# A change to a kernel

A Trainium2 kernel in raw Bass. Each change is traced through the code before it is run; then its result is given, and at the end why.

## The inputs

From the reference program:

~~~python
D_MODEL = 1024
BATCH = 1
SEQ = 1024
DEPTH = 2
CTX_LEN = 256
GRID_W = 64
WIN_HEADS = 8
WIN_KV_HEADS = 2
WIN_GROUP = WIN_HEADS // WIN_KV_HEADS
WIN_HEAD_DIM = 64
WINDOW = 128
BAND_BLOCK = 128
MLA_HEADS = 8
MLA_Q_RANK = 384
MLA_KV_RANK = 256
MLA_NOPE_DIM = 64
MLA_ROPE_DIM = 32
MLA_V_DIM = 64
QUERY_BLOCK = 128
N_EXPERTS = 16
CAPACITY_FACTOR = 2
EXPERT_FF = 1024
ROPE_THETA = 10000.0
LN_EPS = 1e-5
RMS_EPS = 1e-6
NEG_INF = -1e30
ALPHA = (2 * DEPTH) ** 0.25
BETA = (8 * DEPTH) ** -0.25
N_BRANCH = 2
WIN_Q_W = WIN_HEADS * WIN_HEAD_DIM
WIN_KV_W = WIN_KV_HEADS * WIN_HEAD_DIM
MLA_OUT_W = MLA_HEADS * MLA_V_DIM
WIN_SCALE = WIN_HEAD_DIM ** -0.5
MLA_SCALE = (MLA_NOPE_DIM + MLA_ROPE_DIM) ** -0.5
KEY_SIZES = [WIN_KV_W, WIN_KV_W, MLA_KV_RANK, MLA_ROPE_DIM]
QUERY_SIZES = [WIN_Q_W, MLA_Q_RANK, N_BRANCH * D_MODEL]
KEY_COLS = sum(KEY_SIZES)
IN_COLS = KEY_COLS + sum(QUERY_SIZES)
kernel_name = "hybrid_dit_gqa_mla_ecmoe"
_drawn_inputs = setup_inputs
def setup_inputs(seed: int = 0) -> dict:
    key = jax.random.key(seed)
    ks = jax.random.split(key, 24)
    f32 = jnp.float32
    L, D = DEPTH, D_MODEL
    def nrm(k, shape, scale):
        return jax.random.normal(k, shape, f32) * scale
    def gain(k, shape):
        return 1.0 + 0.02 * jax.random.normal(k, shape, f32)
    return {
        "x": nrm(ks[0], (BATCH, SEQ, D), 1.0),
        "c": nrm(ks[1], (BATCH, D), 1.0),
        "ctx": nrm(ks[2], (BATCH, CTX_LEN, D), 1.0),
        "c_ctx": nrm(ks[3], (D,), 1.0),
        "w_ada": nrm(ks[4], (L, D, 6 * D), 0.5 * D ** -0.5),
        "b_ada": nrm(ks[5], (L, 6 * D), 0.02),
        "w_in": nrm(ks[6], (L, D, IN_COLS), D ** -0.5),
        "attn_sink": nrm(ks[7], (L, WIN_HEADS), 0.5),
        "mla_q_norm": gain(ks[8], (L, MLA_Q_RANK)),
        "mla_kv_norm": gain(ks[9], (L, MLA_KV_RANK)),
        "w_uq": nrm(ks[10], (L, MLA_Q_RANK, MLA_HEADS * (MLA_NOPE_DIM + MLA_ROPE_DIM)), MLA_Q_RANK ** -0.5),
        "w_ukv": nrm(ks[11], (L, MLA_KV_RANK, MLA_HEADS * (MLA_NOPE_DIM + MLA_V_DIM)), MLA_KV_RANK ** -0.5),
        "w_oa": nrm(ks[12], (L, WIN_Q_W, D), WIN_Q_W ** -0.5),
        "w_ob": nrm(ks[13], (L, MLA_OUT_W, D), MLA_OUT_W ** -0.5),
        "w_out": nrm(ks[14], (L, D, D), BETA * D ** -0.5),
        "ln1_g": gain(ks[15], (L, D)),
        "ln1_b": nrm(ks[16], (L, D), 0.02),
        "w_router": nrm(ks[17], (L, D, N_EXPERTS), D ** -0.5),
        "w_exp_gate": nrm(ks[18], (L, N_EXPERTS, D, EXPERT_FF), D ** -0.5),
        "w_exp_up": nrm(ks[19], (L, N_EXPERTS, D, EXPERT_FF), D ** -0.5),
        "w_exp_down": nrm(ks[20], (L, N_EXPERTS, EXPERT_FF, D), BETA * EXPERT_FF ** -0.5),
        "ln2_g": gain(ks[21], (L, D)),
        "ln2_b": nrm(ks[22], (L, D), 0.02),
    }
def setup_inputs(seed=0):
    import zlib
    import numpy as np
    out = dict(_drawn_inputs(seed))
    spreads = {}
    factors = {'ctx': 8.0,
     'c_ctx': 4.205,
     'b_ada': 8.0,
     'attn_sink': 64.0,
     'mla_q_norm': 8.0,
     'mla_kv_norm': 8.0,
     'w_uq': 8.0,
     'w_oa': 2.807,
     'w_ob': 2.815}
    for name, (base, spread) in spreads.items():
        noise = np.random.default_rng([zlib.crc32(name.encode()), seed]).standard_normal(out[name].shape)
        drawn = base * np.exp(spread * noise) if base else spread * noise
        out[name] = __import__('jax').numpy.asarray(drawn.astype(out[name].dtype))
    for name, factor in factors.items():
        out[name] = (out[name] * factor).astype(out[name].dtype)
    return out
~~~

## The kernel

This version passes the check below. Parts that the changes do not touch are left out, as marked.

~~~python
from contextlib import ExitStack
import concourse.bass as bass
import numpy as np
from concourse import mybir
F32 = mybir.dt.float32
U32 = mybir.dt.uint32
ALU = mybir.AluOpType
ACT = mybir.ActivationFunctionType
AX = mybir.AxisListType
P = 128
D = 1024
KD = D // P
CTX, SEQ = 256, 1024
TOK = CTX + SEQ
TC, TT = CTX // P, TOK // P
DEPTH = 2
GRID_W = 64
WH, WKV, WD = 8, 2, 64
# ... lines 19 to 21 left out
E, FF = 16, 1024
CAP_L, CAP_C = 2 * SEQ // E, 2 * CTX // E
THETA = 10000.0
LN_EPS, RMS_EPS, NEG = 1e-5, 1e-6, -1e30
ALPHA = float((2 * DEPTH) ** 0.25)
# ... lines 27 to 30 left out
def ds(i, n):
    return slice(i, i + n) if isinstance(i, int) else bass.ds(i, n)
class Sems:
    def __init__(self, sems, before=None):
        self.sems, self.before = sems, before or {}
    def __getitem__(self, name):
        return self.sems[name]
    def __call__(self, name, n):
        return self.sems[name], n + self.before.get(name, 0)
# ... lines 40 to 46 stand in the diff
    n |= {k: 2 * TT for k in "xT ukv uq tK tQ kT_cp qM_cp".split()}
# ... lines 48 to 54 stand in the diff
    n |= {k: 16 * E * g for k in "gat sc".split()}
    n |= {k: 8 * E for k in "au sil act yt".split()}
    n |= {k: 4 * E for k in "yc_a yc_d".split()}
    n |= {k: 2 * E for k in "xgT bk ylat".split()}
    n["yctx"] = 2 * E * ctx
    return n
def build(nc, a, out):
    with ExitStack() as ctx:
        def dram(name, shape):
            return nc.dram_tensor(name, shape, F32, kind="Internal").ap()
        mod_d = dram("mod_rows", (DEPTH, 96, P))
# ... lines 66 to 69 left out
        z_d = dram("moe_sum", (TOK, D))
# ... lines 71 to 73 left out
        PS = ctx.enter_context(nc.psum_tensor("PS", [P, 8, 512], F32))
# ... lines 75 to 82 left out
        ident = at(0, P)
        modT = at(128, DEPTH, 2, 6, KD)
        silc = at(320, 2, KD)
        gcol = at(336, DEPTH, 5)
        epsc = at(346, 2)
        sinks = at(352, DEPTH, 2, WH)
        stat = at(384, 96)
        ones1 = at(480, 2)
        R = 512
        RING, SLOT = 12, KD * 256
        O = R + RING * SLOT
# ... lines 94 to 97 left out
        mrow = at(O + 18600, DEPTH, P)
# ... lines 99 to 102 left out
        xb = at(R + 16896, D)
# ... lines 104 to 141 left out
        zs = at(O + 6144, D)
# ... lines 143 to 146 left out
        afft = at(O + 22816, TT, E)
# ... lines 148 to 159 left out
        xgc = at(O + 11264, D)
        xgT = at(O + 12288, KD, 160)
        actT = at(O + 13568, KD, 160)
        yT = at(O + 14848, KD, 160)
# ... lines 164 to 168 left out
        z2 = at(O + 19584, 2, D)
        o2 = at(O + 21632, 2, D)
        gb2 = at(O + 23680, 2, D)
        TL = [list(range(TT)), list(range(TC, TT))]
        NT = [len(t) for t in TL]
        NPAIR = [n // 2 for n in NT]
# ... lines 175 to 179 left out
        G = Sems(sems("const_in cond_in cT silc ada_in0 ada_in1 ada rowc mod_st0 mod_st1 modr_in modT modT_cp mod1 bars".split()))
        counts = layer_counts(TT, NCH[0], 32 + 4 * 80, 1)
        own = sems(counts)
        L = [Sems(own), Sems(own, counts)]
        block = ctx.enter_context(nc.Block())
        def x_rows(l, t):
            if l:
                return xs_d[ds(t * P, P), :]
            if isinstance(t, int) and t < TC:
                return a["ctx"][0, t * P:(t + 1) * P, :]
            return a["x"][0, ds((t - TC) * P, P), :]
        def tiles(eng, body, first=0):
# ... lines 192 to 221 left out
        def peeled(eng, n, body):
            body(0)
            with eng.Fori(1, n) as i:
                body(i)
        def with_first(eng, body):
            body(0, False)
            body(1, False)
            with eng.Fori(2, E - 1) as e:
# ... lines 230 to 232 left out
        def _(sp):
            def ld(dst, src, sem):
                sp.dma_start(dst, src).then_inc(sem, 16)
            ld(ident, a["ident"], G["const_in"])
            ld(crow[0:8, :], a["c"].rearrange("b (k p) -> (b k) p", p=P), G["cond_in"])
            ld(crow[8:16, :], a["c_ctx"].rearrange("(k p) -> k p", p=P), G["cond_in"])
            for l in range(DEPTH):
# ... lines 240 to 243 left out
            def proj_weights(l):
                w = a["w_in"][l].rearrange("(k p) n -> p k n", p=P)
                parts = []
                for j in range(4):
                    for g in range(2):
                        c0 = C_QA + (g * 4 + j) * WD
                        parts.append((w_pj[:, :, (2 * j + g) * WD:(2 * j + g + 1) * WD], w[:, :, c0:c0 + WD]))
                parts.append((w_pj[:, :, 512:1024], w[:, :, C_KA:C_KR]))
                parts.append((w_pj[:, :, 1024:1408], w[:, :, C_CQ:C_G]))
                parts.append((w_pj[:, :, 1408:1440], w[:, :, C_KR:C_QA]))
                parts.append((w_uq, a["w_uq"][l].rearrange("(k p) n -> p k n", p=P)))
                parts.append((w_ukv, a["w_ukv"][l].rearrange("(k p) n -> p k n", p=P)))
                return parts
            def ada_chunk(l, i):
                for u in range(2):
                    j = l * 12 + i * 2 + u
                    if not isinstance(j, int) or j >= 2:
                        sp.wait_ge(G["ada"], j - 1)
                    cols = ds((i * 2 + u) * 512, 512)
                    ld(adaw[l][:, u], a["w_ada"][l].rearrange("(k p) n -> p k n", p=P)[:, :, cols], G[f"ada_in{u}"])
                    ld(adab[l][0:1, u, :], a["b_ada"][l:l + 1, cols], G[f"ada_in{u}"])
            def ada_weights(l):
                w = proj_weights(0)
                for i in range(6):
                    ada_chunk(l, i)
                    for dst, src in w[i * len(w) // 6:(i + 1) * len(w) // 6]:
                        ld(dst, src, L[0]["wp_in"])
                ld(xb, x_rows(0, 0), L[0]["x_in"])
            def ada_rows(l):
                sp.wait_ge(G["mod_st0"], 16 * 6 * (l + 1))
                sp.wait_ge(G["mod_st1"], 16 * 6 * (l + 1))
                ld(mrow[0:96, l, :], mod_d[l], G["modr_in"])
            ada_weights(0)
            for l in range(DEPTH):
                s = L[l]
                if l:
                    sp.wait_ge(*L[l - 1]("au", 8 * E))
                    for dst, src in proj_weights(l):
                        ld(dst, src, s["wp_in"])
                    sp.wait_ge(*L[l - 1]("sc", 32 * E))
                ld(tabs, a["rope"].rearrange("(t p) n -> p t n", p=P), s["wp_in"])
                if l == 0:
                    ada_rows(0)
                w = a["w_in"][l].rearrange("(k p) n -> p k n", p=P)
                def keep_x(t):
                    sp.wait_ge(*L[0]("g2", t + 1))
                    ld(xs_d[ds(t * P, P), :], xb, L[0]["out_st"])
                if l:
                    keep_x(0)
                def step(t, n, last):
                    sp.wait_ge(*s("h_a", t + 1))
                    sp.wait_ge(*s("h_d", t + 1))
                    ld(hT_d[:, :, ds(t * P, P)], hts, s["h_st"])
                    if not last and l == 0:
                        sp.wait_ge(*s("xT", 2 * t + 2))
                        ld(xb, x_rows(l, t + 1), s["x_in"])
                    if not last and l:
                        keep_x(t + 1)
                    sp.wait_ge(*s("qW_cp", t + 1))
                    ld(qW_d[ds(t, 1)].rearrange("o p n -> (o p) n"), qWs.rearrange("p a b -> p (a b)"), s["qW_st"])
                    sp.wait_ge(*s("qM_cp", 2 * t + 2))
                    ld(qM_d[ds(t, 1)].rearrange("o p n -> (o p) n"), qMs[0:MQ].rearrange("p a b -> p (a b)"), s["qM_st"])
                tiles(sp, step)
                def q_tile(t0, u):
                    ld(qMt[0:MQ, u].rearrange("p a b -> p (a b)"), qM_d[ds(t0 + u, 1)].rearrange("o p n -> (o p) n"), s[f"q_in{u}"])
                    ld(qWt[:, u].rearrange("p a b -> p (a b)"), qW_d[ds(t0 + u, 1)].rearrange("o p n -> (o p) n"), s[f"q_in{u}"])
                sp.wait_ge(*s("h_st", 16 * TT))
                if l:
                    sp.wait_ge(*L[0]("out_st", 16 * TT))
                for u in range(2):
                    q_tile(TL[l][0], u)
                for u in range(2):
                    ld(mask[:, u, :], a["wmask"], s["m_in"])
                sp.wait_ge(*s("qM_st", 16 * TT))
                sp.wait_ge(*s("qW_st", 16 * TT))
                sp.wait_ge(*s("m_in", 32))
                def pair(p, t0, lp):
                    for u in range(2):
                        if not (isinstance(p, int) and p == 0):
                            sp.wait_ge(*s("sM", p * 16 - 8 + 8 * u))
                            sp.wait_ge(*s("sW", p * 16 - 8 + 8 * u))
                            sp.wait_ge(*s("mxW", p * 16 - 8 + 8 * u))
# ... lines 326 to 333 left out
                def weights(i):
                    for u in range(2):
                        f = i * 2 + u
                        if not isinstance(i, int):
                            sp.wait_ge(*s("g", (f - 1) * NCH[l]))
# ... lines 339 to 344 left out
                sp.wait_ge(*s("pv", 32 * NPAIR[l]))
# ... lines 346 to 349 left out
                ld(w_o, a["w_out"][l].rearrange("(k p) n -> p k n", p=P), s["wo_in"])
                def ring_load(e, c):
                    if c < 8:
                        src, blk = a["w_exp_up" if c % 2 else "w_exp_gate"][l], c // 2
                    else:
                        src, blk = a["w_exp_down"][l], c - 8
                    v = src[ds(e, 1)].rearrange("o (k p) n -> p (o k) n", p=P)
                    ld(ring[:, c], v[:, :, blk * 256:(blk + 1) * 256], s[f"ring{c // 2 if c < 8 else c - 4}"])
                sp.wait_ge(*s("mrg", 8 * NCH[l]))
                ld(gb1[:, 0, :], a["ln1_g"][l:l + 1, :].to_broadcast([P, D]), s["lnc_in"])
                ld(gb1[:, 1, :], a["ln1_b"][l:l + 1, :].to_broadcast([P, D]), s["lnc_in"])
                for v in range(2):
                    ld(m2b[:, v, :], mod_bc(l, v, 2), s["lnc_in"])
                ld(wrt, a["w_router"][l].rearrange("(k p) e -> p k e", p=P), s["lnc_in"])
                for v in range(2):
                    ld(m5b[:, v, :], mod_bc(l, v, 5), s["m5_in"])
                ld(xr, x_rows(l, TL[l][0]), s["xr_in"])
                def step1(t, n, last):
                    n = t - TL[l][0]
                    if not last:
                        sp.wait_ge(*s("zs", n + 1))
                        ld(xr, x_rows(l, t + 1), s["xr_in"])
                    sp.wait_ge(*s("x1", n + 1))
                    ld(x1_d[ds(t * P, P), :], x1t, s["x1_st"])
                    sp.wait_ge(*s("z_set", n + 1))
                    ld(z_d[ds(t * P, P), :], zs, s["z_st"])
# ... lines 376 to 378 left out
                if l == 0:
                    ada_chunk(1, 0)
                tiles(sp, step1, TL[l][0])
                if l == 0:
                    with sp.Fori(1, 6) as i:
                        ada_chunk(1, i)
                    ada_rows(1)
                    sp.wait_ge(G["ada"], 24)
                sp.wait_ge(*s("y", NT[l]))
                for c in range(ahead, RING):
                    ring_load(0, c)
                def experts(e):
                    for c in range(RING):
                        if c < 8:
                            sp.wait_ge(*s("au", (e - 1) * 8 + (c // 2) * 2 + 2))
                        else:
                            sp.wait_ge(*s("yt", (e - 1) * 8 + (c - 8) * 2 + 2))
# ... lines 396 to 401 stand in the diff
                n = len(pairs_)
                for i, (lt, rh) in enumerate(pairs_):
                    m = pe.matmul(o, lt, rh, start=start and i == 0, stop=stop and i == n - 1)
                return m
            def tr(o, i):
                return pe.transpose(o, i, ident)
            pe.wait_ge(G["const_in"], 16 * 7)
            pe.wait_ge(G["cond_in"], 32)
            pe.matmul(PS[:, 7, 0:16], crow[0:16, :], ident[0:16, 0:16], start=True, stop=True).then_inc(G["cT"], 1)
            pe.wait_ge(G["silc"], 2)
            def ada_products(l, between=None):
# ... lines 413 to 421 left out
                with pe.Fori(1, 4) as i:
# ... lines 423 to 425 left out
                with pe.Fori(4, 6) as i:
                    chunk(i)
                pe.wait_ge(G["modr_in"], 16 * (l + 1))
                pe.matmul(PS[:, 3, 0:96], mrow[0:96, l, :], ident[0:96, 0:96], start=True, stop=True).then_inc(G["modT"], 1)
            ada_products(0)
            for l in range(DEPTH):
                s = L[l]
                def x_transposes(t):
                    if l:
                        pe.wait_ge(*L[0]("g2", t + 1))
                    else:
                        pe.wait_ge(*s("x_in", (t + 1) * 16))
                    for c in range(2):
                        for k in range(4):
                            m = tr(PS[:, 4 + c, k * P:(k + 1) * P], xb[:, (c * 4 + k) * P:(c * 4 + k + 1) * P])
# ... lines 441 to 444 left out
                pe.wait_ge(*s("wp_in", 16 * 14))
                def step(t, n, last):
# ... lines 447 to 456 left out
                    if kv_only:
                        pe.nop(nofuse=True).then_inc(s["p0"], 1)
# ... lines 459 to 485 left out
                    tr(PS[:, 1, 0:P], rW[:, 8:10, :]).then_inc(s["tW"], 1)
# ... lines 487 to 538 left out
                def pair(p, t0, lp, lp_next):
# ... lines 540 to 542 left out
                    def transposes(j, k, c):
# ... lines 544 to 555 left out
                        m.then_inc(s["tr"], 1)
# ... lines 557 to 599 left out
                def merge_block(i, u):
                    f = i * 2 + u
                    for ci, (c0, cn) in enumerate(CH[l]):
# ... lines 603 to 608 left out
                        if isinstance(q, int) and q == 0:
                            pe.wait_ge(*s("fcp", 4 * NPAIR[l]))
# ... lines 611 to 626 left out
                pe.wait_ge(*s("wo_in", 16))
                def y_half(t, c):
                    n = t - TL[l][0]
                    pe.wait_ge(*s("mst", 2 * n + c + 1))
                    if c == 0 and not (isinstance(n, int) and n == 0):
                        pe.wait_ge(*s("y_used", n))
# ... lines 633 to 635 left out
                    m.then_inc(s["y" if c else "y_mid"], 1)
                def x1_transposes(t):
                    n = t - TL[l][0]
                    pe.wait_ge(*s("x1", n + 1))
                    if not (isinstance(n, int) and n == 0):
                        pe.wait_ge(*s("h2a", n))
                        pe.wait_ge(*s("h2d", n))
                    for c in range(2):
                        for k in range(4):
                            m = tr(PS[:, 2 + c, k * P:(k + 1) * P], x1t[:, (c * 4 + k) * P:(c * 4 + k + 1) * P])
                        m.then_inc(s["x1T"], 1)
                def router(t):
                    n = t - TL[l][0]
                    if isinstance(n, int) and n == 0:
                        pe.wait_ge(*s("lnc_in", 16 * 5))
                    pe.wait_ge(*s("h2a", n + 1))
                    pe.wait_ge(*s("h2d", n + 1))
                    if not (isinstance(n, int) and n == 0):
                        pe.wait_ge(*s("rt_cp", n))
                    mms(PS[:, 4, 0:E], [(h2t[:, k, :], wrt[:, k, :]) for k in range(KD)]).then_inc(s["rt"], 1)
                def y_step(t):
                    y_half(t, 0)
                    if not isinstance(t, int) or t - TL[l][0] >= 2:
                        router(t - 2)
                    y_half(t, 1)
                    if not isinstance(t, int) or t - TL[l][0] >= 1:
                        x1_transposes(t - 1)
                for t in range(TL[l][0], TC + 2):
                    y_step(t)
                with pe.Fori(TC + 2, TT) as t:
                    y_step(t)
                router(TT - 2)
                x1_transposes(TT - 1)
# ... lines 669 to 675 stand in the diff
                    pe.matmul(PS[:, 2, 0:E], idxf[0:E, :], ident[0:E, 0:E], start=True, stop=True)
                    m = pe.matmul(PS[:, 2, E:2 * E], vals[0:E, :], ident[0:E, 0:E], start=True, stop=True)
                    if l == 0:
                        pe.matmul(PS[0:CAP_C, 2, 2 * E:3 * E], idcf[0:E, :], ident[0:E, 0:E], start=True, stop=True)
                        m = pe.matmul(PS[0:CAP_C, 2, 3 * E:4 * E], valc[0:E, :], ident[0:E, 0:E], start=True, stop=True)
                    m.then_inc(s["sel"], 1)
                if l + 1 < DEPTH:
                    pe.wait_ge(*s("y_used", NT[l]))
                    pe.wait_ge(*s("h2d", NT[l]))
# ... lines 685 to 688 left out
                def xg_transposes(e):
                    pe.wait_ge(*s("gat", (e + 1) * 16 * (2 - l)))
                    if l == 0 and not (isinstance(e, int) and e <= 1):
                        pe.wait_ge(*s("ylat", 2 * (e - 1)))
                        pe.wait_ge(*s("yctx", 2 * (e - 1)))
                    for c in range(2):
                        for k in range(4):
                            m = tr(PS[:, c, k * P:(k + 1) * P], xg[:, (c * 4 + k) * P:(c * 4 + k + 1) * P])
                        if l or c == 0:
# ... lines 698 to 704 stand in the diff
                    pe.wait_ge(*s("yc_d", e * 4 + 4))
                    for r in range(2):
# ... lines 707 to 713 stand in the diff
                    pe.wait_ge(*s("xa", e + 1))
                    pe.wait_ge(*s("xd", e + 1))
                    for f in range(KD):
                        if f % 2 == 0:
                            pe.wait_ge(*s(f"ring{f // 2}", (e + 1) * 32))
                        if not (first and f < 2):
                            pe.wait_ge(*s("act", e * 8 + f - 1))
                        for h in range(2):
                            m = mms(PS[:, 3 + f % 2, h * N:(h + 1) * N],
# ... lines 723 to 749 left out
        def _(act):
# ... lines 751 to 765 left out
            for l in range(DEPTH):
# ... lines 767 to 777 left out
                def norm_x(t):
                    q = L[0]
                    act.wait_ge(*q("st2", t + 1))
                    A(stat[:, 24:25], stat[:, 27:28], ACT.Sqrt, bias=epsc[:, 0:1]).then_inc(q["sq2"], 1)
                    act.wait_ge(*q("rs2", t + 1))
                    A(o2[:, 0, :], z2[:, 0, :], ACT.Identity, scale=stat[:, 12:13], bias=stat[:, 13:14]).then_inc(q["n2"], 1)
# ... lines 784 to 788 left out
                def step(t, n, last):
# ... lines 790 to 793 left out
                    act.drain()
                    act.wait_ge(*s("p2", t + 1))
                    A(junk[:, 0:QR], PS[:, 2, 0:QR], ACT.Square, accum_out=stat[:, 1:2])
                    act.drain()
# ... lines 798 to 810 left out
                    for i, g in enumerate((1, 0)):
# ... lines 812 to 814 left out
                        src = PS[:, 5 + g, :].rearrange("p (h c) -> p h c", h=4)
# ... lines 816 to 822 left out
                    for i, g in enumerate((1, 0)):
                        act.wait_ge(*s("tK", 2 * t + i + 1))
                        A(kT[0:MQ, g * 4:(g + 1) * 4, ds(t * P, P)], PS[0:MQ, 5 + g, :].rearrange("p (h c) -> p h c", h=4), ACT.Copy).then_inc(s["kT_cp"], 1)
                tiles(act, step)
                def pair(p, t0, lp, lp_next, leading=False):
# ... lines 828 to 830 left out
                    def expo(j, k):
# ... lines 832 to 834 left out
                        if k == 0:
                            nk = TOK if wide else CTX
                            if j or not start:
                                act.wait_ge(*s("tr", ch0 + (chunk_count(j - 1, 1, full) if j else 0)))
# ... lines 839 to 844 left out
                    def copy_chunk(j, k, c):
                        nkt = ((10, 5)[k]) if full else 2
                        a0, a1 = c * 4, min(c * 4 + 4, nkt)
                        act.wait_ge(*s("tr", ch0 + chunk_count(j, k, full) + c + 1))
                        A((PTM, PTW)[k][:, a0:a1, :].rearrange("p a b -> p (a b)"), PS[:, 5, 0:(a1 - a0) * P], ACT.Copy).then_inc(s["pt"], 1)
                    def turn(u):
                        for kk in range(2):
                            act.wait_ge(*s("fT", (p * 2 + u) * 2 + kk + 1))
                            A((obT, oaT)[kk][:, :, ds((t0 + u) * P, P)], PS[:, 5, :].rearrange("p (a b) -> p a b", a=4), ACT.Copy).then_inc(s["fcp"], 1)
# ... lines 854 to 857 left out
                    for j in range(16):
# ... lines 859 to 867 left out
                        if j in (7, 15):
                            act.wait_ge(*s("es", p * 2 + j // 8 + 1))
                            A(stat[:, 16:24], stat[:, 8:16], ACT.Exp).then_inc(s["tot"], 1)
# ... lines 871 to 887 left out
                def ln_a(t):
                    n = t - TL[l][0]
                    act.wait_ge(*s("lnv", n + 1))
                    A(stat[:, 7:8], stat[:, 9:10], ACT.Sqrt, bias=epsc[:, 0:1]).then_inc(s["lnr"], 1)
                    act.wait_ge(*s("lnb", n + 1))
                    A(xn, zt, ACT.Identity, scale=stat[:, 10:11], bias=stat[:, 11:12]).then_inc(s["lnn"], 1)
                    act.wait_ge(*s("x1", n + 1))
                    if not (isinstance(n, int) and n == 0):
                        act.wait_ge(*s("z_st", 16 * n))
                    A(zs, x1t, ACT.Copy, scale=ALPHA).then_inc(s["z_set"], 1)
                def tr_a(t):
# ... lines 899 to 901 left out
                    if not (isinstance(n, int) and n == 0):
                        act.wait_ge(*s("rt", n))
# ... lines 904 to 906 left out
                    m.then_inc(s["h2a"], 1)
                def logits_a(t):
                    act.wait_ge(*s("rt", t - TL[l][0] + 1))
                    A(logit[:, ds(t, 1), :].rearrange("p o e -> p (o e)"), PS[:, 4, 0:E], ACT.Copy).then_inc(s["rt_cp"], 1)
# ... lines 911 to 923 left out
                tl = TL[l][0]
                act.wait_ge(*s("sm_m", 1))
                A(afft[:, tl:TT, :], afft[:, tl:TT, :], ACT.Exp).then_inc(s["sm_e"], 1)
# ... lines 927 to 943 left out
                def expert(e, last):
# ... lines 945 to 951 left out
                    for d in range(0, KD if l == 0 else 0, 2):
# ... lines 953 to 955 left out
                        A(yT[:, d, 0:N], PS[:, 5, 0:N], ACT.Copy).then_inc(s["yc_a"], 1)
# ... lines 957 to 960 left out
                def norm_pair(i):
                    for u in range(2):
                        n = i * 2 + u
                        act.wait_ge(*s("st2", n + 1))
                        A(stat[:, 24 + u:25 + u], stat[:, 27 + 2 * u:28 + 2 * u], ACT.Sqrt, bias=epsc[:, 0:1]).then_inc(s["sq2"], 1)
                        act.wait_ge(*s("rs2", n + 1))
                        if u == 0 and not isinstance(i, int):
                            act.wait_ge(*s("out_st", i * 32))
                        A(o2[:, u, :], z2[:, u, :], ACT.Identity, scale=stat[:, 12 + 2 * u:13 + 2 * u], bias=stat[:, 13 + 2 * u:14 + 2 * u]).then_inc(s["n2"], 1)
                    for u in range(2):
                        n = i * 2 + u
                        act.wait_ge(*s("g2", n + 1))
                        act.dma_start(out[0, ds(n * P, P), :], o2[:, u, :]).then_inc(s["out_st"], 16)
                peeled(act, NPAIR[l], norm_pair)
            act.wait_ge(*L[DEPTH - 1]("out_st", 16 * NT[DEPTH - 1]))
        @block.vector
        def _(dve):
            def TTR(o, x, y, op):
                return dve.tensor_tensor(o, x, y, op)
# ... lines 980 to 983 left out
            for l in range(DEPTH):
                dve.tensor_scalar(sinks[:, l, 1, :], sinks[:, l, 0, :], -1.0, None, ALU.mult).then_inc(G["bars"], 1)
# ... lines 986 to 992 left out
            def rope(dst, src, table, h, half, tmp):
# ... lines 994 to 1005 left out
                dve.drain()
                return TTR(dst, dst, tmp, ALU.add)
            for l in range(DEPTH):
                s = L[l]
                if l:
                    dve.wait_ge(*L[l - 1]("sc", 16 * E * 2))
                def zeros():
                    dve.memset(kaZ.rearrange("p a b -> p (a b)"), 0.0)
                    dve.memset(va[:, TT, :], 0.0)
                    dve.drain()
# ... lines 1016 to 1025 left out
                def norm_x(t):
                    q = L[0]
                    dve.wait_ge(*q("z_in0", (t + 1) * 16))
                    for h in range(2):
                        dve.bn_stats(stat[:, 32 + 6 * h:38 + 6 * h], z2[:, 0, h * 512:(h + 1) * 512])
                    dve.drain()
                    dve.bn_aggr(stat[:, 26:28], stat[:, 32:44]).then_inc(q["st2"], 1)
                    dve.wait_ge(*q("sq2", t + 1))
                    dve.reciprocal(stat[:, 12:13], stat[:, 24:25])
                    dve.drain()
                    dve.tensor_scalar(stat[:, 13:14], stat[:, 26:27], stat[:, 12:13], -1.0, ALU.mult, ALU.mult).then_inc(q["rs2"], 1)
                    dve.wait_ge(*q("n2", t + 1))
                    TTR(o2[:, 0, :], o2[:, 0, :], gb2[:, 0, :], ALU.mult)
                    dve.drain()
                    if not (isinstance(t, int) and t == 0):
                        dve.wait_ge(*s("xT", 2 * t))
                        dve.wait_ge(*q("out_st", 16 * t))
                    TTR(xb, o2[:, 0, :], gb2[:, 1, :], ALU.add).then_inc(q["g2"], 1)
                if l:
                    zeros()
                    dve.wait_ge(*L[0]("gb2_in", 32))
# ... lines 1047 to 1050 left out
                dve.wait_ge(*s("wp_in", 16 * 14))
                def step(t, n, last):
# ... lines 1053 to 1067 left out
                    src = PS[:, 0:2, :].rearrange("p b n -> p (b n)")[:, 0:640].rearrange("p (h c) -> p h c", c=WD)
                    rope(rW, src, tab[:, 0:128], 10, 16, rC).then_inc(s["ropeW"], 1)
                    rope(krr.unsqueeze(1), PS[:, 2, QR:QR + ROPE].unsqueeze(1), tab[:, 128:192], 1, 8, krt.unsqueeze(1)).then_inc(s["used_d"], 1)
                    dve.drain()
# ... lines 1072 to 1076 left out
                    for g in range(2):
                        dve.wait_ge(*s("uq", 2 * t + g + 1))
                        src = PS[:, 3 + g, 0:384].rearrange("p (h c) -> p h c", h=4)
                        dve.tensor_copy(qsb[:, g * 4:(g + 1) * 4, 0:NOPE], src[:, :, 0:NOPE])
                        m = rope(qsb[:, g * 4:(g + 1) * 4, NOPE:], src[:, :, NOPE:], tab[:, 128:192], 4, 8, tmpm)
                        dve.drain() if g == 0 else None
# ... lines 1083 to 1094 left out
                def pair(p, t0, lp, lp_next, leading=False):
# ... lines 1096 to 1098 left out
                    def stats(j, k):
                        u, h = HEADS[j]
                        wide = full or j == 16
                        if k == 0:
# ... lines 1103 to 1105 left out
                            dve.drain()
                            dve.tensor_scalar(stat[:, 32 + u * 8 + h:33 + u * 8 + h], stat[:, 31:32], MSCALE, None, ALU.mult).then_inc(s["mxM"], 1)
                        else:
# ... lines 1109 to 1112 left out
                            if j or not start:
                                dve.wait_ge(*s("tr", ch0 + chunk_count(j, 0, full)))
# ... lines 1115 to 1118 left out
                            dve.drain()
                            dve.tensor_scalar(stat[:, 48 + u * 8 + h:49 + u * 8 + h], stat[:, 30:31], -1.0, sinks[:, l, 1, h:h + 1],
                                              ALU.mult, ALU.min).then_inc(s["mxW"], 1)
                    def copy_chunk(j):
                        dve.wait_ge(*s("tr", ch0 + chunk_count(j, 0, full) + 2))
                        dve.tensor_copy(PTM[:, 4:8, :].rearrange("p a b -> p (a b)"), PS[:, 5, :]).then_inc(s["pt"], 1)
                    def finish(u):
                        dve.wait_ge(*s("pW", p * 16 + 8 * u + 8))
                        TTR(stat[:, 8:16], stat[:, 48 + u * 8:56 + u * 8], sinks[:, l, 0, :], ALU.add).then_inc(s["es"], 1)
                        dve.wait_ge(*s("tot", p * 2 + u + 1))
                        TTR(stat[:, 80 + u * 8:88 + u * 8], stat[:, 80 + u * 8:88 + u * 8], stat[:, 16:24], ALU.add)
                        dve.drain()
                        dve.reciprocal(stat[:, 80 + u * 8:88 + u * 8], stat[:, 80 + u * 8:88 + u * 8])
                        dve.reciprocal(stat[:, 64 + u * 8:72 + u * 8], stat[:, 64 + u * 8:72 + u * 8])
                        dve.drain()
# ... lines 1134 to 1136 left out
                        for kk, c in ((0, 64), (1, 80)):
                            r = stat[:, c + u * 8:c + 8 + u * 8].unsqueeze(2).to_broadcast([P, 8, 64])
                            TTR(osb[:, kk, :].rearrange("p (h d) -> p h d", h=8), PS[:, 6 + kk, :].rearrange("p (h d) -> p h d", h=8), r, ALU.mult).then_inc(s["osb"], 1)
# ... lines 1140 to 1152 left out
                def merge_block(f, u):
                    for ci, (c0, cn) in enumerate(CH[l]):
# ... lines 1155 to 1159 left out
                        dve.drain()
                        TTR(mrgT[:, ds(f, 1), c0:c0 + cn].rearrange("p o n -> p (o n)"), sg[:, set_, 0, 0:cn], sg[:, set_, 1, 0:cn], ALU.add).then_inc(s["mrg"], 1)
# ... lines 1162 to 1166 left out
                dve.wait_ge(*s("lnc_in", 16 * 5))
                def ln_d(t):
# ... lines 1169 to 1171 left out
                    TTR(zt, PS[:, 0:2, :].rearrange("p b n -> p (b n)"), m2b[:, v, :], ALU.mult).then_inc(s["y_used"], 1)
                    if not (isinstance(n, int) and n == 0):
                        tr_d(t - 1)
                    dve.drain()
                    dve.wait_ge(*s("xr_in", (n + 1) * 16))
                    dve.scalar_tensor_tensor(out=zt, in0=xr, scalar=ALPHA, in1=zt, op0=ALU.mult, op1=ALU.add).then_inc(s["zs"], 1)
                    dve.drain()
                    for h in range(2):
                        dve.bn_stats(stat[:, 12 + 6 * h:18 + 6 * h], zt[:, h * 512:(h + 1) * 512])
                    dve.drain()
                    dve.bn_aggr(stat[:, 8:10], stat[:, 12:24]).then_inc(s["lnv"], 1)
                    dve.wait_ge(*s("lnr", n + 1))
                    dve.reciprocal(stat[:, 10:11], stat[:, 7:8])
                    dve.drain()
                    dve.tensor_scalar(stat[:, 11:12], stat[:, 8:9], stat[:, 10:11], -1.0, ALU.mult, ALU.mult).then_inc(s["lnb"], 1)
                    dve.wait_ge(*s("lnn", n + 1))
                    TTR(xn, xn, gb1[:, 0, :], ALU.mult)
                    dve.drain()
                    if not (isinstance(n, int) and n == 0):
                        dve.wait_ge(*s("x1T", 2 * n))
                        dve.wait_ge(*s("x1_st", 16 * n))
                        dve.wait_ge(*s("z_set", n))
                    TTR(x1t, xn, gb1[:, 1, :], ALU.add).then_inc(s["x1"], 1)
                def tr_d(t):
# ... lines 1196 to 1198 left out
                    if not (isinstance(n, int) and n == 0):
                        dve.wait_ge(*s("rt", n))
# ... lines 1201 to 1203 left out
                    m.then_inc(s["h2d"], 1)
# ... lines 1205 to 1209 left out
                tl = TL[l][0]
                nt = NT[l]
                dve.wait_ge(*s("rt_cp", nt))
# ... lines 1213 to 1215 left out
                dve.drain()
                TTR(av, lg, stat[:, 32:32 + nt].unsqueeze(2).to_broadcast([P, nt, E]), ALU.subtract).then_inc(s["sm_m"], 1)
                dve.wait_ge(*s("sm_e", 1))
                dve.tensor_reduce(stat[:, 32:32 + nt], av, AX.X, ALU.add)
                dve.drain()
                dve.reciprocal(stat[:, 32:32 + nt], stat[:, 32:32 + nt])
                dve.drain()
                TTR(av, av, stat[:, 32:32 + nt].unsqueeze(2).to_broadcast([P, nt, E]), ALU.mult).then_inc(s["aff"], 1)
                dve.wait_ge(*s("affT", 1))
                dve.tensor_copy(affT[0:E, tl * P:TOK], PS[0:E, 5:8, :].rearrange("p b n -> p (b n)")[:, tl * P:TOK])
                dve.drain()
                for src0, vv, ii, ff, cap, base in (
# ... lines 1228 to 1230 left out
                    for r in range(cap // 8):
                        o8 = vv[0:E, r * 8:(r + 1) * 8]
                        dve.max(o8, cur)
                        dve.drain()
                        dve.max_index(ii[0:E, r * 8:(r + 1) * 8], o8, cur)
                        if r < cap // 8 - 1:
                            nx = affT[0:E, src0:src0 + n] if r % 2 else wk[0:E, 0:n]
                            dve.match_replace(nx, o8, cur, -1.0)
                            dve.drain()
                            cur = nx
                    dve.drain()
                    dve.tensor_scalar(ff[0:E, :], ii[0:E, :], float(base), None, ALU.add)
                    dve.drain()
                dve.drain().then_inc(s["topk"], 1)
# ... lines 1245 to 1251 left out
                dve.wait_ge(*s("m5_in", 32))
                dve.drain()
# ... lines 1254 to 1267 left out
                def rows_out(e):
                    if not (isinstance(e, int) and e == 0):
                        dve.wait_ge(*s("sc", e * 16 * (2 - l)))
                    stage(e, 2, "stage_s")
                    for r in range(2):
# ... lines 1273 to 1276 left out
                        dve.scalar_tensor_tensor(out=Y[:, r * 512:(r + 1) * 512], in0=PS[:, ((7, 0), (5, 6))[l][r], :], scalar=affS[:, 0, ds(e, 1)],
                                                 in1=m5b[:, 0, r * 512:(r + 1) * 512], op0=ALU.mult, op1=ALU.mult).then_inc(s["ylat"], 1)
                        if l == 0:
                            dve.scalar_tensor_tensor(out=Yc[0:CAP_C, r * 512:(r + 1) * 512], in0=PS[0:CAP_C, 1 + r, :],
                                                     scalar=affS[0:CAP_C, 1, ds(e, 1)], in1=m5b[0:CAP_C, 1, r * 512:(r + 1) * 512],
                                                     op0=ALU.mult, op1=ALU.mult).then_inc(s["yctx"], 1)
                def expert(e, last):
# ... lines 1284 to 1287 left out
                    for f in range(KD):
                        dve.wait_ge(*s("sil", e * 8 + f + 1))
                        TTR(actT[:, f, 0:N], silb[:, f % 2, 0:N], PS[:, 3 + f % 2, N:2 * N], ALU.mult).then_inc(s["act"], 1)
# ... lines 1291 to 1294 left out
                    for d in range(1, KD if l == 0 else 0, 2):
# ... lines 1296 to 1298 left out
                        dve.tensor_copy(yT[:, d, 0:N], PS[:, 6, 0:N]).then_inc(s["yc_d"], 1)
                    if l:
                        rows_out(e)
                stage(0, 0, "stage_g")
                if l + 1 < DEPTH:
                    ada_scales(l + 1)
                rows_d(0)
                with_first(dve, expert)
                if l == 0:
                    rows_out(E - 1)
                if l < DEPTH - 1:
                    continue
                dve.wait_ge(*s("gb2_in", 32))
# ... lines 1312 to 1318 stand in the diff
                        dve.bn_aggr(stat[:, 26 + 2 * u:28 + 2 * u], stat[:, 32:44]).then_inc(s["st2"], 1)
                        dve.wait_ge(*s("sq2", n + 1))
                        dve.reciprocal(stat[:, 12 + 2 * u:13 + 2 * u], stat[:, 24 + u:25 + u])
                        dve.drain()
                        dve.tensor_scalar(stat[:, 13 + 2 * u:14 + 2 * u], stat[:, 26 + 2 * u:27 + 2 * u], stat[:, 12 + 2 * u:13 + 2 * u], -1.0,
                                          ALU.mult, ALU.mult).then_inc(s["rs2"], 1)
# ... lines 1325 to 1333 stand in the diff
                with pool.Fori(i0, i1) as i:
                    for u in range(2):
                        pool.wait_ge(G["rowc"], l * 12 + i * 2 + u + 1)
                        dst = mod_d[l].rearrange("(v k) p -> v (k p)", v=2)[:, ds((i * 2 + u) * 512, 512)]
                        pool.dma_start(dst, adar[0:2, u, :]).then_inc(G[f"mod_st{u}"], 16)
            ada_stores(0, 0, 6)
            for l in range(DEPTH):
                s = L[l]
                pool.wait_ge(*s("mrg", 8 * NCH[l]))
                tl = TL[l][0]
                def take(t):
                    n = t - tl
                    for c in range(2):
                        if not (isinstance(n, int) and n == 0):
                            pool.wait_ge(*s("y" if c else "y_mid", n))
                        pool.tensor_copy(mst[:, c * 4:c * 4 + 4, :], mrgT[:, c * 4:c * 4 + 4, ds(t * P, P)]).then_inc(s["mst"], 1)
                take(tl)
                with pool.Fori(tl + 1, TT) as t:
                    take(t)
                if l + 1 < DEPTH:
# ... lines 1354 to 1357 left out
                def gather(e):
# ... lines 1359 to 1361 left out
                    pool.nop(nofuse=True)
                    pool.indirect_dma_start(out=xg, out_offset=None, in_=x1_d,
                                            in_offset=bass.IndirectOffsetOnAxis(ap=icur[:, 0:1], axis=0)).then_inc(s["gat"], 16)
                    if l == 0:
                        pool.nop(nofuse=True)
                        pool.indirect_dma_start(out=xgc[0:CAP_C, :], out_offset=None, in_=x1_d,
                                                in_offset=bass.IndirectOffsetOnAxis(ap=icur[0:CAP_C, 1:2], axis=0)).then_inc(s["gat"], 16)
                def scatter(e):
                    pool.wait_ge(*s("stage_s", e + 1))
                    pool.wait_ge(*s("ylat", 2 * e + 2))
                    if not (isinstance(e, int) and e == 0):
                        pool.wait_ge(*s("sc", e * 16 * (2 - l)))
                    pool.nop(nofuse=True)
                    pool.indirect_dma_start(out=z_d, out_offset=bass.IndirectOffsetOnAxis(ap=icur[:, 2:3], axis=0), in_=Y,
                                            in_offset=None, compute_op=ALU.add).then_inc(s["sc"], 16)
                    if l == 0:
                        pool.wait_ge(*s("yctx", 2 * e + 2))
                        pool.nop(nofuse=True)
                        pool.indirect_dma_start(out=z_d, out_offset=bass.IndirectOffsetOnAxis(ap=icur[0:CAP_C, 3:4], axis=0),
                                                in_=Yc[0:CAP_C, :], in_offset=None, compute_op=ALU.add).then_inc(s["sc"], 16)
# ... lines 1382 to 1387 left out
                if l + 1 < DEPTH:
                    ada_stores(l + 1, 4, 6)
                pool.dma_start(gb2[:, 0, :], a["ln2_g"][l:l + 1, :].to_broadcast([P, D])).then_inc(s["gb2_in"], 16)
                pool.dma_start(gb2[:, 1, :], a["ln2_b"][l:l + 1, :].to_broadcast([P, D])).then_inc(s["gb2_in"], 16)
                with_first(pool, expert)
                scatter(E - 1)
                pool.wait_ge(*s("sc", 16 * E * (2 - l)))
                if l == 0:
                    pool.dma_start(z2[:, 0, :], z_d[0:P, :]).then_inc(s["z_in0"], 16)
                    with pool.Fori(1, TT) as t:
# ... lines 1398 to 1409 stand in the diff
    n = np.arange(SEQ)
    pos = np.stack([n // GRID_W, n % GRID_W], 1).astype(np.float32)
    cols = []
    for dim in (WD, ROPE):
        nf = dim // 4
        inv = np.power(np.float32(THETA), -np.arange(nf, dtype=np.float32) / np.float32(nf)).astype(np.float32)
        ang = pos[:, :, None] * inv
        c, s = np.cos(ang), np.sin(ang)
        cols.append(np.stack([c, c], 2).reshape(SEQ, dim))
        cols.append(np.stack([-s, s], 2).reshape(SEQ, dim))
    lat = np.concatenate(cols, 1)
    still = np.concatenate([np.ones((CTX, WD)), np.zeros((CTX, WD)), np.ones((CTX, ROPE)), np.zeros((CTX, ROPE))], 1)
# ... lines 1422 to 1430 left out
    return {"ident": np.eye(P, dtype=np.float32), "rope": rope, "wmask": mask, "edge": edge}
# ... lines 1432 to 1447 left out
~~~

## The check

Each version is built for the chip and then run in the instruction-level simulator with its race detector on. The run must end, and the outputs must be finite and agree with the reference within bounds. A version can fail by a data race, a semaphore race, a deadlock, NaN or inf, wrong values, a read of memory that it has not written, or a refusal by the build. The simulator fills memory that was never written with NaN and refuses most reads of bytes that still belong to an earlier tile.

## Change 1, to the kernel above

~~~diff
--- before.py
+++ after.py
@@ -40,7 +40,7 @@
 def layer_counts(tiles, chunks, tr, ctx):
     pairs, g = tiles // 2, 1 + ctx
     n = dict(wp_in=14 * 16, q_in0=pairs * 32, q_in1=pairs * 32, mk_in0=pairs * 16, mk_in1=pairs * 16, m_in=32, tr=tr, pt=tr, pv=pairs * 32, hT_in0=16, hT_in1=16, hT_in2=16, mw_in0=KD * 32, mw_in1=KD * 32,
-             wo_in=16, lnc_in=5 * 16, m5_in=32, z_in0=16 * tiles, z_in1=0, gb2_in=32, out_st=16 * tiles)
+             wo_in=16, lnc_in=5 * 16, m5_in=32, z_in0=16 * tiles, zl_in0=0, zl_in1=0, gb2_in=32, out_st=16 * tiles)
     n |= {f"ring{i}": 16 * E * (2 if i < 4 else 1) for i in range(8)}
     n |= {k: 16 * TT for k in "x_in h_st qW_st qM_st".split()}
     n |= {k: TT for k in "h_a h_d p1 p2 p0 rms rstd norm latT latc_a latc_d used_d ropeW kr kn qro tW qW_cp ka_cp".split()}
@@ -48,7 +48,7 @@
     n |= {k: 16 * pairs for k in "sM sW mxM mxW pM pW".split()}
     n |= {k: KD * chunks for k in "g sg mrg".split()}
     n |= {k: 16 * tiles for k in "xr_in x1_st z_st".split()}
-    n |= {k: tiles for k in "es tot y y_mid y_used lnv lnr lnb lnn x1 h2a h2d zs z_set rt rt_cp st2 sq2 rs2 n2 g2".split()}
+    n |= {k: tiles for k in "es tot y y_mid y_used lnv lnr lnb lnn x1 h2a h2d zs z_set rt rt_cp st2 sq2 rs2 n2 gain2 g2".split()}
     n |= {k: 2 * tiles for k in "osb fT fcp x1T mst".split()}
     n |= {k: 1 for k in "sm_m sm_e aff affT topk sel sel_cp".split()}
     n |= {k: E for k in "stage_g stage_s xa xd".split()}
@@ -396,6 +396,15 @@
                         ring_load(e, c)
                 with sp.Fori(1, E) as e:
                     experts(e)
+                if l == DEPTH - 1:
+                    t0 = TL[l][0]
+                    sp.wait_ge(*s("sc", 16 * E))
+                    for u in range(2):
+                        ld(z2[:, u, :], z_d[(t0 + u) * P:(t0 + u + 1) * P, :], s[f"zl_in{u}"])
+                    with sp.Fori(0, NPAIR[l] - 1) as i:
+                        for u in range(2):
+                            sp.wait_ge(*s("n2", i * 2 + u + 1))
+                            ld(z2[:, u, :], z_d[ds((i * 2 + u + 2 + t0) * P, P), :], s[f"zl_in{u}"])
         @block.tensor
         def _(pe):
             def mms(o, pairs_, start=True, stop=True):
@@ -669,7 +678,7 @@
                 router(TT - 1)
                 pe.wait_ge(*s("aff", 1))
                 for i, t in enumerate(TL[l]):
-                    m = pe.matmul(PS[0:E, 5 + t // 4, (t % 4) * P:(t % 4 + 1) * P], afft[:, t, :], ident, start=True, stop=True)
+                    m = tr(PS[0:E, 5 + t // 4, (t % 4) * P:(t % 4 + 1) * P], afft[:, t, :])
                 m.then_inc(s["affT"], 1)
                 def select():
                     pe.wait_ge(*s("topk", 1))
@@ -698,7 +707,7 @@
                             m.then_inc(s["xgT"], 1)
                     if l == 0:
                         for k in range(KD):
-                            m = pe.matmul(PS[:, 2, k * 32:(k + 1) * 32], xgc[0:CAP_C, k * P:(k + 1) * P], ident[0:CAP_C, 0:CAP_C], start=True, stop=True)
+                            m = pe.transpose(PS[:, 2, k * 32:(k + 1) * 32], xgc[0:CAP_C, k * P:(k + 1) * P], ident[0:CAP_C, 0:CAP_C])
                         m.then_inc(s["xgT"], 1)
                 def back(e):
                     pe.wait_ge(*s("yc_a", e * 4 + 4))
@@ -707,7 +716,7 @@
                         for j in range(4):
                             m = tr(PS[:, (7, 0)[r], j * P:(j + 1) * P], yT[:, r * 4 + j, 0:P])
                         for j in range(4):
-                            m = pe.matmul(PS[0:CAP_C, 1 + r, j * P:(j + 1) * P], yT[:, r * 4 + j, P:P + CAP_C], ident, start=True, stop=True)
+                            m = pe.transpose(PS[0:CAP_C, 1 + r, j * P:(j + 1) * P], yT[:, r * 4 + j, P:P + CAP_C], ident)
                         m.then_inc(s["bk"], 1)
                 def expert(e, last):
                     first = isinstance(e, int) and e == 0
@@ -1312,7 +1321,7 @@
                 with dve.Fori(0, NPAIR[l]) as i:
                     for u in range(2):
                         n = i * 2 + u
-                        dve.wait_ge(*s(f"z_in{u}", (i + 1) * 16))
+                        dve.wait_ge(*s(f"zl_in{u}", (i + 1) * 16))
                         for h in range(2):
                             dve.bn_stats(stat[:, 32 + 6 * h:38 + 6 * h], z2[:, u, h * 512:(h + 1) * 512])
                         dve.drain()
@@ -1325,9 +1334,7 @@
                     for u in range(2):
                         n = i * 2 + u
                         dve.wait_ge(*s("n2", n + 1))
-                        TTR(o2[:, u, :], o2[:, u, :], gb2[:, 0, :], ALU.mult)
-                        dve.drain()
-                        TTR(o2[:, u, :], o2[:, u, :], gb2[:, 1, :], ALU.add).then_inc(s["g2"], 1)
+                        TTR(o2[:, u, :], o2[:, u, :], gb2[:, 0, :], ALU.mult).then_inc(s["gain2"], 1)
         @block.gpsimd
         def _(pool):
             def ada_stores(l, i0, i1):
@@ -1398,12 +1405,11 @@
                         pool.wait_ge(*s("n2", t))
                         pool.dma_start(z2[:, 0, :], z_d[ds(t * P, P), :]).then_inc(s["z_in0"], 16)
                 else:
-                    for u in range(2):
-                        pool.dma_start(z2[:, u, :], z_d[(tl + u) * P:(tl + u + 1) * P, :]).then_inc(s[f"z_in{u}"], 16)
-                    with pool.Fori(0, NPAIR[l] - 1) as i:
+                    with pool.Fori(0, NPAIR[l]) as i:
                         for u in range(2):
-                            pool.wait_ge(*s("n2", i * 2 + u + 1))
-                            pool.dma_start(z2[:, u, :], z_d[ds((i * 2 + u + 2 + tl) * P, P), :]).then_inc(s[f"z_in{u}"], 16)
+                            pool.wait_ge(*s("gain2", i * 2 + u + 1))
+                            pool.nop(nofuse=True)
+                            pool.tensor_tensor(o2[:, u, :], o2[:, u, :], gb2[:, 1, :], ALU.add).then_inc(s["g2"], 1)
 _INS = ["x", "c", "ctx", "c_ctx", "w_ada", "b_ada", "w_in", "attn_sink", "mla_q_norm", "mla_kv_norm", "w_uq", "w_ukv",
         "w_oa", "w_ob", "w_out", "ln1_g", "ln1_b", "w_router", "w_exp_gate", "w_exp_up", "w_exp_down", "ln2_g", "ln2_b"]
 def _tables():
~~~

### Trace

1. The diff, hunk by hunk.
 a. `layer_counts`: adds `zl_in0=0, zl_in1=0` beside `z_in0` and `z_in1`.
 b. `layer_counts`: adds `gain2` to the list of names whose count is `tiles`.
 c. SP, after `experts`: for `l == DEPTH - 1`, loads `z2[:, u, :]` from `z_d`. It waits on `sc` and `n2` and increments `zl_in0` and `zl_in1`.
 d. PE router part: `afft` matmul against `ident` becomes `tr`, into `PS[0:E, 5..7]`.
 e. PE `xg_transposes`: the `xgc` matmul becomes a transpose into bank 2.
 f. PE `back`: the `yT[:, ., P:P+CAP_C]` matmul becomes a transpose into banks 1 and 2, partitions 0 to 31.
 g. DVE last loop: waits on `zl_in{u}` instead of `z_in{u}`.
 h. DVE last loop: keeps the gain multiply and increments `gain2`; the drain and the bias add go.
 i. Pool last part: the `z2` loads go; a `tensor_tensor` add on `o2` with `gb2[:, 1, :]` waits on `gain2` and increments `g2`.

2. Semaphore bookkeeping. `own = sems(counts)` creates one semaphore per name. `L = [Sems(own), Sems(own, counts)]`, and `__call__` returns `n + self.before.get(name, 0)`. Layer 0 waits therefore use the raw number, and layer 1 waits add the full layer 0 count. `counts = layer_counts(TT, NCH[0], ..., 1)` gives `tiles` = TT = 1280 / 128 = 10. Each name's number must equal the increments that layer 0 really makes.

3. `zl_in0` and `zl_in1`: the offset is 0. Does layer 0 increment them? The SP block is under `if l == DEPTH - 1`, so only layer 1 does. The DVE wait is `zl_in{u} >= (i + 1) * 16`. SP raises each by 16 for trip i=0 before its loop, then once per loop trip, with NPAIR[1] = 8 // 2 = 4 and `Fori(0, 3)`. Totals are 16, 32, 48, 64, matching i = 0, 1, 2, 3. Only one DMA per semaphore can be in flight, because the next load waits for `n2` of the same slot. This closes.

4. SP load order. `sp.wait_ge(*s("sc", 16 * E))` resolves to 16·16·2 + 256 = 768. Layer 0 makes 2 scatters per expert, 512 in all, and layer 1 makes 16 scatters, 256 more. The full 768 means all scatters have landed, as the Trainium skill's DMA page says of the full increment. Reads of `z_d` then follow all writes by scatter. The removed Pool loads stood behind the same wait, which still precedes the branch in Pool. Inside the loop, slot u is overwritten after `n2 >= 10 + 2i + u + 1`. ACT increments `n2` on the `o2` write that reads `z2[:, u, :]`, and it does so after `rs2`, which follows `bn_stats` on the same slot. Both readers are finished. This closes.

5. PE transposes. `tr` uses `ident` of 128 by 128 with `afft[:, t, :]` of [128, 16], output [16, 128]. The shapes agree with in.T @ ident. For t = 2 the bank is 5, columns 256 to 383; for t = 9 the bank is 7, columns 128 to 255. The `xgc` case is in [32, 128], identity [32, 32], output [128, 32], for k = 7 columns 224 to 255. The `back` case is in [128, 32], output [32, 128] in bank 1 + r. All are float32, so the pairing rule for 1- and 2-byte transposes in the Trainium skill's PSUM page does not apply. Each replaced matmul was a lone `start=True, stop=True` write, so no open sum depends on it. The increments `affT`, `xgT` and `bk` stay on the last instruction. These close.

6. The Pool add: operand legality. `o2` and `gb2` are float32 in SBUF, so GpSimd may read and write them. `gb2` was written by Pool's DMAs with `gb2_in`, and DVE waits `gb2_in` at 32 (plus the layer 0 offset of 32) before its first multiply. The Pool add comes after a DVE increment, so `gb2` is ready by that chain. `o2` in and out of the same instruction is elementwise on the same partitions. The two neighbouring Pool adds touch different slots.

7. The count of `gain2`. The Pool wait in layer 1 is `pool.wait_ge(*s("gain2", i * 2 + u + 1))`. With i = 0, u = 0 this is 0 + 0 + 1 plus `before["gain2"]`, which hunk b sets to 10. The wait is for 11. Question: does layer 0 raise `gain2` by 10?
 The DVE code that normalizes layer 0's result is `norm_x`. Its lines are `dve.wait_ge(*q("n2", t + 1))`, then `TTR(o2[:, 0, :], o2[:, 0, :], gb2[:, 0, :], ALU.mult)` with no `then_inc`, then a drain and `TTR(xb, ...).then_inc(q["g2"], 1)`. There is no `gain2` increment there. The name is new in this diff, and the only line of the diff that increments it is in the last loop of DVE, which is behind `if l < DEPTH - 1: continue`. Lines that the diff leaves unchanged were valid without any semaphore of this name, so none of them can name it.
 So `gain2` stands at 0 when layer 1's last loop starts.

8. What the last loop can reach. For i = 0 DVE handles both slots: `st2`, `sq2`, `rs2` proceed against ACT, whose waits have offset 10 and whose names layer 0 really raised by 10 in `norm_x`. ACT increments `n2` twice. DVE then multiplies and raises `gain2` to 1, then 2. Pool waits for 11 and stays there.
 ACT, after the two `n2`, executes `act.wait_ge(*s("g2", n + 1))` for n = 0, that is 10 + 1 = 11. `g2` is 10 from layer 0, and the only layer 1 producer is the Pool add, which is blocked. ACT stays there.
 SP sees `n2` at 11 and 12, loads tiles of pair 1 into both slots, and then waits for `n2` at 13, which does not come.
 DVE goes to i = 1, waits `zl_in0 >= 32`, which arrives, runs `bn_stats`, raises `st2`, and waits for `sq2` at 10 + 3 = 13. ACT is stuck on `g2`, so this never comes.
 All four engines wait: Pool on `gain2` 11 with value 2, ACT on `g2` 11 with value 10, DVE on `sq2`, SP on `n2`. Even if ACT were free, the whole layer makes NT[1] = 8 increments of `gain2`, which is under 11.

9. Could the offset be escaped? `g2` and `n2` use the same `tiles` list and are correct because `norm_x` raises them for t = 0 to 9. `z_in1=0` shows the convention for a name that layer 0 does not raise. Hunk a follows it for `zl_in*`; hunk b does not for `gain2`. The offset of 10 stands.

10. Other places before the hang. The ACT write to `o2[:, u, :]` in trip i ≥ 1 waits on `out_st` of i·32, which covers the stores that follow the Pool add; `out_st` has offset 160, raised in layer 0 by `keep_x` ten times. No race appears before the block, since the first Pool add never runs. The first part of the kernel changes only by the transposes of step 5.

11. Weighing. The transposes, the new SP loads and the Pool operands hold by the printed lines. The one fault is the `gain2` offset of 10 with no layer 0 increments, and it blocks every schedule at the first pair of the last normalization, before any output row is stored. No build refusal or earlier race is seen. The forecast is a deadlock.

Verdict before the run: it deadlocks (chance of passing: 3 in 100).

### Result

The version deadlocked.

~~~text
DeadlockException: Deadlock detected!
simulate(): machine quiescent with 6 timeline(s) still parked — deadlock:
  Core 0: PL waits for DVE, DVE waits for ACT, ACT waits for PL.
  The program has branches, so an instruction said to be still to come may never run.
  Core 0: PL is stuck at I-15090 (EventSemaphore, just before kernel.py:1412): gain2 (Sem207) is 2 and must be >= 11. DVE I-14714 (TensorTensor, kernel.py:988) adds 1 on each pass of its loop, and DVE is stuck in that loop at I-14699; 1 more instruction would add to it.
  Core 0: DVE is stuck at I-14699 (Reciprocal, kernel.py:1330): sq2 (Sem204) is 12 and must be >= 13. ACT I-11505 (Activation, kernel.py:974) would add 1, but comes 5 instructions after I-11492, where ACT is stuck; 1 more instruction would add to it.
  Core 0: ACT is stuck at I-11492 (DMACopy, kernel.py:982): g2 (Sem208) is 10 and must be >= 11. PL I-15091 (TensorTensor, kernel.py:1412) would add 1, but comes 1 instruction after I-15090, where PL is stuck; 1 more instruction would add to it.
  Core 0: PE is stuck at I-15107 (EventSemaphore, just after kernel.py:413): barrier_Pool_Activation_PE_DVE_SP_release (Sem97) is 0 and must be >= 1. PL I-15114 (EventSemaphore) would add 4, but comes 10 instructions after I-15090, where PL is stuck.
  Core 0: SP is stuck at I-15176 (FusedRegOps, just before kernel.py:235): n2 (Sem206) is 12 and must be >= 13. ACT I-11512 (Activation, kernel.py:978) would add 1, but comes 7 instructions after I-11492, where ACT is stuck; 1 more instruction would add to it.
~~~

## Trying a fix

Step 7 found this. PL's line shows `gain2` at 2, needing 11: the offset of 10 that layer 0 never earns. The lines for ACT and DVE follow from it. The count must be 0, like `zl_in0` and `zl_in1`, the other new names, which are already right.

~~~diff
--- before.py
+++ after.py
@@ -41,5 +41,5 @@
     pairs, g = tiles // 2, 1 + ctx
     n = dict(wp_in=14 * 16, q_in0=pairs * 32, q_in1=pairs * 32, mk_in0=pairs * 16, mk_in1=pairs * 16, m_in=32, tr=tr, pt=tr, pv=pairs * 32, hT_in0=16, hT_in1=16, hT_in2=16, mw_in0=KD * 32, mw_in1=KD * 32,
-             wo_in=16, lnc_in=5 * 16, m5_in=32, z_in0=16 * tiles, zl_in0=0, zl_in1=0, gb2_in=32, out_st=16 * tiles)
+             wo_in=16, lnc_in=5 * 16, m5_in=32, z_in0=16 * tiles, zl_in0=0, zl_in1=0, gain2=0, gb2_in=32, out_st=16 * tiles)
     n |= {f"ring{i}": 16 * E * (2 if i < 4 else 1) for i in range(8)}
     n |= {k: 16 * TT for k in "x_in h_st qW_st qM_st".split()}
@@ -49,5 +49,5 @@
     n |= {k: KD * chunks for k in "g sg mrg".split()}
     n |= {k: 16 * tiles for k in "xr_in x1_st z_st".split()}
-    n |= {k: tiles for k in "es tot y y_mid y_used lnv lnr lnb lnn x1 h2a h2d zs z_set rt rt_cp st2 sq2 rs2 n2 gain2 g2".split()}
+    n |= {k: tiles for k in "es tot y y_mid y_used lnv lnr lnb lnn x1 h2a h2d zs z_set rt rt_cp st2 sq2 rs2 n2 g2".split()}
     n |= {k: 2 * tiles for k in "osb fT fcp x1T mst".split()}
     n |= {k: 1 for k in "sm_m sm_e aff affT topk sel sel_cp".split()}
~~~

Pool now waits for `gain2` at 1 to 8, and DVE raises it once per slot, eight times in all. Each add then raises `g2`, ACT stores the row and proceeds to the next pair. The name stays in `counts`, so its semaphore is still created. The remaining risk is a race or a wrong value in the Pool adds or later trips, which the deadlock hid; their printed waits appear to order every access. Chance of passing: 93 in 100.

The patched version passed the check.

The run confirms that the patched version ends and meets every check, so the Pool adds and SP loads now run in order; it was not run on a chip. The patch cures the fault: the layer 1 waits for `gain2` count only layer 1's increments. It gives up no part of the change and adds no order. No other printed place needs mending. No run tested a hunk alone, so none is proven singly.

## Why change 1 failed

A layer 1 wait asks for `n + self.before.get(name, 0)`, so each entry in `layer_counts` must equal what is really added to that semaphore before layer 1's own increments. Some of these, such as those of `keep_x`, are made under `L[0]` in the pass with `l` at 1. Before the change, layer 1's gain multiply and bias add stood together on DVE with a drain between them, so no semaphore and no count was needed there. A chip would hang too, since the semaphore cannot reach its value; the Trainium skill's page on debugging hangs lists unsatisfiable semaphore waits as a cause.

The trace in hindsight. The forecast was right. Step 7 decided it, and steps 8 and 9 hold as well. Step 1a is inexact: hunk a does not put the new names beside `z_in1=0` but in its place, which does no harm, since no printed line of the failing version uses `z_in1`. Step 10 is inexact too: `keep_x` is called only under `if l`, so its ten increments of `L[0]["out_st"]` are made in SP's pass for layer 1, not in layer 0; the offset of 160 still counts them. The first run did not get past the last normalization, so it left the Pool add of step 6 unrun and the values of the transposes of step 5 uncompared. The patched version ran both to the end, and its outputs agreed with the reference.

To carry over. When a change adds a semaphore whose later-layer waits carry an offset from a count table, count the increments really made under that name before the later layer's own, especially where the same work for the earlier layer is done in a separate routine.
